# A change to a kernel

A Trainium2 kernel in raw Bass for eight cores. Each change is traced through the code before it is run; then its result is given, and at the end why.

## The inputs

From the reference program:

~~~python
D_MODEL = 1024
BATCH = 1
SEQ = 1024
DEPTH = 1
CHUNK = 64
MEM_LEN = 256
Q_BLOCK = 128
FOX_HEADS = 8
FOX_HEAD_DIM = 64
FOX_WIDTH = FOX_HEADS * FOX_HEAD_DIM
FORGET_BIAS = 2.0
SSM_GROUP = 16
SSM_WIDTH = 512
SSM_GROUPS = SSM_WIDTH // SSM_GROUP
SSM_STATE = 64
DT_MIN = 1e-3
DT_MAX = 1e-1
CA_HEADS = 8
CA_HEAD_DIM = 64
CA_WIDTH = CA_HEADS * CA_HEAD_DIM
CA_LEFT_CHUNKS = 8
CA_BAND = (CA_LEFT_CHUNKS + 1) * CHUNK
REL_MIN = -(CHUNK - 1)
REL_MAX = 4 * CHUNK
N_REL = REL_MAX - REL_MIN + 1
N_BRANCH = 3
XA_HEADS = 4
XA_HEAD_DIM = D_MODEL // XA_HEADS
D_FF = 2816
CONV_WIDTH = 3
DN_ALPHA = (2 * DEPTH) ** 0.25
DN_BETA = (8 * DEPTH) ** -0.25
LN_EPS = 1e-5
NEG_INF = -1e30
_SPLITS = (FOX_WIDTH, FOX_WIDTH, FOX_WIDTH, FOX_HEADS, SSM_WIDTH,
           CA_WIDTH, CA_WIDTH, CA_WIDTH, D_MODEL, D_MODEL, D_MODEL)
N_IN = sum(_SPLITS)
kernel_name = "hybrid_fox_s5_chunkattn_deepnorm"
~~~

The reference program's inputs, by name, type and shape, before any split over the cores:

~~~text
x: float32 [1, 1024, 1024]
mem: float32 [1, 256, 1024]
w_in: float32 [1, 1024, 6664]
b_in: float32 [1, 6664]
ssm_lambda_re: float32 [1, 32, 64]
ssm_lambda_im: float32 [1, 32, 64]
ssm_log_dt: float32 [1, 32]
ssm_b_re: float32 [1, 32, 64, 16]
ssm_b_im: float32 [1, 32, 64, 16]
ssm_c_re: float32 [1, 32, 16, 64]
ssm_c_im: float32 [1, 32, 16, 64]
ssm_d: float32 [1, 512]
ca_rel_bias: float32 [1, 8, 320]
w_fox_o: float32 [1, 512, 1024]
w_ssm_glu: float32 [1, 512, 2048]
w_ca_o: float32 [1, 512, 1024]
w_o: float32 [1, 1024, 1024]
xa_wq: float32 [1, 1024, 1024]
xa_wkv: float32 [1, 1024, 2048]
xa_wo: float32 [1, 1024, 1024]
ffn_w_up: float32 [1, 1024, 5632]
ffn_conv_w: float32 [1, 3, 2816]
ffn_conv_b: float32 [1, 2816]
ffn_w_down: float32 [1, 2816, 1024]
ln_g: float32 [1, 3, 1024]
ln_b: float32 [1, 3, 1024]
~~~

## The kernel

This version passes the check below. Parts that the changes do not touch are left out, as marked.

~~~python
from contextlib import ExitStack
import concourse.bass as bass
from concourse import mybir
F32 = mybir.dt.float32
F32R = mybir.dt.float32r
BF16 = mybir.dt.bfloat16
ALU = mybir.AluOpType
ACT = mybir.ActivationFunctionType
AXX = mybir.AxisListType.X
CORES = 8
P = 128
D = 1024
S = 1024
KD = D // P
HALF = 512
HD = 64
HEADS = 8
PAIRS = HEADS // 2
QN = S // CORES
HALO = 2
OWN = QN + HALO
NX = S + HALO
PRIOR = NX - OWN
NPB = PRIOR // P
K0 = HALO
# ... lines 26 to 30 left out
XH_HEADS = 4
FF_TILES = 22
# ... lines 33 to 38 left out
TWO_PI = 6.283185307179586
RND = 12582912.0
PI_A = 6.28125
PI_B = 1014.0 / 2 ** 19
PI_C = TWO_PI - PI_A - PI_B
ST = 16
NPRM = 17
VN = 132
PC = 4 * 256
# ... lines 48 to 51 left out
SLOT0, N_SLOTS = {}, 0
# ... lines 53 to 55 left out
NA = SLOT0["fq"]
RAW_A = 2
RING = 4
PAIR_LIST = []
# ... lines 60 to 68 left out
for _m, (_name, _j, _) in enumerate(PAIR_LIST):
    PAIR0.setdefault(_name, _m)
# ... lines 71 to 81 stand in the diff
    place, gate = {n: n % RAW_A for n in range(NA)}, {}
    free = [(-1, b) for b in range(8)] + sorted((m, b) for b, m in EXTRA_HOMES)
    for n in range(NA, N_SLOTS):
# ... lines 85 to 87 left out
HOME, HOME_GATE = homes()
def pair_bank(m):
    name, j, _ = PAIR_LIST[m]
# ... lines 91 to 95 left out
PAIR_BANK = [pair_bank(m) for m in range(len(PAIR_LIST))]
# ... lines 97 to 99 left out
def emptied_count(m):
    act = PAIR_LIST[m][0] in ACT_EMPTIES
    return sum((PAIR_LIST[k][0] in ACT_EMPTIES) == act for k in range(m + 1))
# ... lines 103 to 111 stand in the diff
    BLOCKS += [(SLOT0["fv"] + _s, "fv", _s, b) for b in range(8)]
for _s in range(2):
    BLOCKS += [(SLOT0["ck"] + _s, "ck", 2 * _s + f, c) for f in range(2) for c in range(2)]
for _s in range(2):
    BLOCKS += [(SLOT0["cv"] + _s, "cv", _s, b) for b in range(6)]
FIRST = {}
# ... lines 118 to 124 stand in the diff
TABLE_GROUPS = ST // 2
TURN_AFTER = {FIRST[SLOT0["fk"] + 1] + _h: range(4 * _h, 4 * _h + 4) for _h in range(2)}
G_AFTER = {}
for _t, _b in enumerate([1, 1, 2, 2, 3, 3] + [4, 4, 5, 6, 7, 8, 9, 10, 10, 11]):
# ... lines 129 to 134 left out
_fill = STAGE_PAIRS["gs"][1:] + STAGE_PAIRS["glu"] + STAGE_PAIRS["gate"] + STAGE_PAIRS["foxo"][:2]
FILL_COUNT = (N_UNITS - 1) * [1] + [4]
# ... lines 137 to 144 stand in the diff
def unit_width(u):
    kind, h = UNITS[u]
# ... lines 147 to 156 left out
def hybrid_layer(nc, xT, x_own, memT, w_slots, w_ff, b_ff, b_cols, su_bias, valid_u, valid_k, fox_halo_mask,
                 ca_mask, ca_halo_mask, halo_on, g_row, b_row, back_count, lam_re, lam_im, log_dt, b_re, b_im, c_re, c_im,
                 ssm_d, rel, rel_halo, conv, ln_cols, cum_scratch, out):
    with ExitStack() as ctx:
        sem = lambda name: ctx.enter_context(nc.semaphore(name))
        base, KB = 16512, 1024
        def at(name, kb, cols, dt=F32):
            return nc.alloc_sbuf_tensor_at(name, [P, cols], dt, offset=base + int(kb * KB))
        XH, XL = at("XH", 0, KD * NX, F32R), at("XL", 32.25, KD * NX, F32R)
        WH, WL = at("WH", 80.5, RING * PC, F32R), at("WL", 96.5, RING * PC, F32R)
        KTF, VF = at("KTF", 112.5, PAIRS * S), at("VF", 128.5, 8 * HALF)
        KTC, VC = at("KTC", 144.5, PAIRS * CAK), at("VC", 155.5, 6 * HALF)
        VT = at("VT", 167.5, ST * 2 * VN)
# ... lines 170 to 182 stand in the diff
        HT_ = at("HORNER", 164, 2 * ST * NPB)
        IDN, ONES = at("IDN", 184, P), at("ONES", 184.5, P)
        IDB, CMB = at("IDB", 185, P, BF16), at("CMB", 185.25, P, BF16)
        BC, WARM = at("BC", 185.5, 52), at("WARM", 185.71875, 1)
        CONV, LNC = at("CONV", 185.75, FF_TILES * 4), at("LNC", 186.125, 4 * KD)
        DC = at("DC", 186.375, 8)
        MX = at("MX", 186.5, 8)
        UOWN = at("UOWN", 186.5625, PAIRS * OWN)
        PRM = at("PRM", 188.625, ST * NPRM)
        SP = at("SP", 189.75, 24 * ST)
        BT, CT = at("BT", 191.25, 4 * 256), at("CT", 195.25, ST * 64)
        BP = at("BP", 199.25, 2 * 512)
# ... lines 195 to 201 stand in the diff
        P4, HH = at("P4", 203.375, 4 * OWN), at("HH", 205.4375, 4 * OWN)
        RAWS = [at(f"RAW{b}", kb, 2048) for b, kb in enumerate(
# ... lines 204 to 208 left out
        HT = at("HT", 48.25, 2 * P)
# ... lines 210 to 223 left out
        SXH, HTX = at("SXH", 41.25, MEM), at("HTX", 42.25, 2 * 8)
# ... lines 225 to 232 left out
        PS = ctx.enter_context(nc.psum_tensor("PS", [P, 8 * HALF], F32))
        bank = lambda b: PS[:, b * HALF:(b + 1) * HALF]
        v3 = lambda t, k, n: t[:, :].rearrange("p (k n) -> p k n", k=k)
        v4 = lambda t, k, c, n: t[:, :].rearrange("p (k c n) -> p k c n", k=k, c=c)
        xh, xl = v3(XH, KD, NX), v3(XL, KD, NX)
# ... lines 238 to 244 left out
        utok = v3(UTOK, NPB, HALF)
        pair_out = lambda m, w=OWN: bank(PAIR_BANK[m])[:, 0:2 * w].rearrange("p (f n) -> p f n", f=2)
        def wh(q):
            return WH[:, ring_place(q) * PC:(ring_place(q) + 1) * PC]
# ... lines 249 to 255 stand in the diff
        sub_hi, sub_lo = sem("su_bias_hi"), sem("su_bias_lo")
# ... lines 257 to 263 stand in the diff
        ff_done, cum_out = sem("forget_logits_done"), sem("cum_stored")
        blk_done, blk_free = sem("block_done"), sem("block_copied")
        bt_turned, bt_copied = sem("bt_turned"), sem("bt_copied")
        mags, tt_ready, tt_turned, tj_copied = (sem("magnitudes"), sem("table_ready"), sem("table_turned"),
                                                sem("table_copied"))
        g_done, g_mult, g_used, h0 = sem("g_done"), sem("g_mult"), sem("g_used"), sem("start_state")
        bu, turned, yadd, scanned, back, h_ready, ch, y_done = (
            sem("scan_" + n) for n in ("bu", "turned", "yadd", "scanned", "back", "state", "ch", "y_done"))
        xres_loaded = sem("own_x_loaded")
        qbd_ready = sem("q_halo_ready")
        glu_sig = sem("glu_sigmoid")
        masks_in, halo_in, halo_ready, ca_ready = (sem("chunk_masks_loaded"), sem("halo_bias_loaded"),
                                                   sem("halo_bias_ready"), sem("ca_bias_ready"))
        mb_fox = [sem("fox_rows0"), sem("fox_rows1")]
        mb_ca = [sem("ca_bias0"), sem("ca_bias1")]
        s_ready, s_sum, nmax, exp_done, rsum, p_ready = (sem("att_" + n) for n in (
            "scores", "summed", "nmax", "exp", "rsum", "p_ready"))
        t_ready, t_copied, ht_copied, pv, o_copied = (sem("att_" + n) for n in (
            "turned", "t_copied", "halo_cols", "pv", "o_copied"))
        ffs, ffa, cum_ready, b_ready = (sem("forget_logs"), sem("forget_softplus"), sem("cum_ready"),
                                        sem("b_matrices"))
        y_act = sem("ssm_gelu")
        merged, mem_loaded = sem("merged"), sem("mem_loaded")
        dv = sem("dve_chain")
        lns = [{n: sem(f"ln{k}_{n}") for n in ("mean", "centred", "squared", "var", "veps", "sqrt", "rstd",
                                               "normed0", "normed", "scaled0",
                                               "scaled", "masked")} for k in range(2)]
        ln3 = {n: sem("ln3_" + n) for n in ("params", "turned", "copied", "stats", "step", "sqrt", "ready",
                                              "normed", "scaled", "shifted")}
        xa = {n: sem("xa_" + n) for n in ("q_halo", "s", "max", "nmax", "exp", "rsum", "p", "t", "copied",
                                          "halo_cols", "pv", "out")}
        conv_step, gelu_done = sem("conv_step"), sem("gelu_done")
        out_stored = sem("out_stored")
        spv = lambda j: SP[:, ST * j:ST * j + ST]
        def last_block(n):
            return FIRST.get(n + 1, N_BLOCKS) - 1
        def split_hi(act, q):
            n, h = divmod(q, 2)
            if h == 0:
                act.wait_ge(raw[HOME[n]], 16 * loads_before(n))
                if q >= RING:
# ... lines 305 to 315 stand in the diff
            if PAIR_BEFORE[m] is not None:
                eng.wait_ge(*emptied(PAIR_BEFORE[m]))
        def wait_loaded(pe, m):
            for n in sorted({q // 2 for q in PAIR_PIECE[m]}):
                pe.wait_ge(raw[HOME[n]], 16 * loads_before(n))
        def wait_pair(eng, m):
            eng.wait_ge(pair_done, m + 1)
        def pe_pair(pe, m, x, ready=None):
            dst = pair_out(m)
# ... lines 325 to 327 left out
            for f in range(2):
                for k in range(nk):
                    if ready and f == 0 and k % 4 == 0:
                        pe.wait_ge(*ready(k // 4))
                    w = raw_piece(PAIR_PIECE[m][k // 4])
# ... lines 333 to 346 stand in the diff
                    p0 = {"u": P * b, "fv": K0 + P * b, "cv": CA0 + (64 + P * (b - 1) if b else 0)}[kind]
                    w = slice(kk * 256, kk * 256 + 256)
                    for x_, w_ in ((xh, wh), (xh, wl), (xl, wh)):
                        mm = pe.matmul(dst[:, 0:256], x_[:, k, p0:p0 + P], w_(q)[:, w],
# ... lines 351 to 372 stand in the diff
                act.activation(dst, src[:, 0:256], ACT.Copy).then_inc(blk_free, 1)
            else:
                dst, n, scale, col = {"o": (uown[:, a, :], OWN, 1.0, "su"),
                                      "fk": (ktf[:, a, HALF * b:HALF * b + HALF], HALF, 0.125, "fk"),
                                      "ck": (ktc[:, a, CK_CHUNK * b:CK_CHUNK * (b + 1)], CK_CHUNK, 0.125,
                                             "ck")}[kind]
                c = B_COL[col] + a
                act.activation(dst, src[:, 0:n], ACT.Identity, bias=BC[:, c:c + 1],
                               scale=scale).then_inc(blk_free, 1)
        def pe_prior(pe, t):
# ... lines 383 to 389 stand in the diff
                               start=True, stop=True)
            mm.then_inc(g_done, 1)
        def dve_prior(dve, t):
            g = bank(4 + t % 2)[:, 0:64 * NPB].rearrange("p (n c) -> p n c", c=32)
# ... lines 394 to 514 left out
        def pe_turn(pe, u, g):
# ... lines 516 to 519 left out
            src = prob_tile(u)
# ... lines 521 to 675 left out
        def act_ln_scale(act, which, x, y, w):
            ln = lns[which]
            act.wait_ge(ln["normed"], 1)
            for k in range(4, KD):
                act.activation(y[:, k, :], x[:, k, :], ACT.Identity, bias=ln_col(which, 1, k),
                               scale=ln_col(which, 0, k)).then_inc(ln["scaled"], 1)
# ... lines 682 to 729 left out
        def act_x_turn(act, u):
            src = bank(XT_BANK[u % 2])[:, 0:2 * P].rearrange("p (b q) -> p b q", q=P)
# ... lines 732 to 768 left out
        def pe_down(pe, m):
            wait_banks(pe, m)
            wait_loaded(pe, m)
            dst = bank(PAIR_BANK[m])[:, 0:256]
# ... lines 773 to 803 left out
        def act_rows(act):
# ... lines 805 to 807 left out
            for j in range(4):
                act.activation(quarter(YT, j), quarter(YT, j), ACT.Identity, bias=stat(6),
                               scale=stat(4)).then_inc(ln3["normed"], 1)
        def pool_rows(pool):
            pool.wait_ge(ln3["params"], 32)
# ... lines 813 to 817 left out
        @block.sync
# ... lines 819 to 827 stand in the diff
                    for h in range(2):
                        wait_lo(sp_, 2 * (NA - RAW_A + HOME[n]) + h)
                elif HOME[n] < 4:
                    sp_.wait_ge(blk_done, last_block(NA - 2) + 1)
                else:
                    sp_.wait_ge(blk_done, N_BLOCKS)
# ... lines 834 to 850 stand in the diff
                sp_.dma_start(out[:, j * 256:(j + 1) * 256], quarter(YT, j)).then_inc(out_stored, 16)
# ... lines 852 to 859 stand in the diff
            pool.memset(ONES[:, :], 1.0 / D)
# ... lines 861 to 865 left out
            pool.affine_select(out=IDB[:, :], in_=IDB[:, :], compare_op=ALU.not_equal, fill=1.0,
# ... lines 867 to 874 stand in the diff
                pool_scan(pool, k)
# ... lines 876 to 885 left out
            pool.wait_ge(blk_done, N_BLOCKS)
# ... lines 887 to 928 left out
            for h in range(XH_HEADS):
# ... lines 930 to 932 left out
                src = HTX[:, :].rearrange("p (b q h) -> p b q h", q=HALO, h=XH_HEADS)
                pool.tensor_copy(ptx[:, h % 2, :, 0:HALO], src[:, :, :, h]).then_inc(xa["halo_cols"], 1)
            pool.wait_ge(xa["s"], XH_HEADS + 1)
            for dst, src in ((GROW, g_row), (BROW, b_row)):
                pool.dma_start(dst[:, :], src.partition_broadcast(P)).then_inc(ln3["params"], 16)
            pool_ln_end(pool, 1, rt, OWN)
            pool_rows(pool)
# ... lines 940 to 974 stand in the diff
            act.activation(FFE[0:8, :], FFE[0:8, :], ACT.Ln, bias=DC[0:8, 5:6]).then_inc(ffa, 1)
            def copy_bt():
                for c in range(2):
                    act.wait_ge(bt_turned, c + 1)
                    act.activation(BT[:, c * HALF:(c + 1) * HALF], bank(6 + c), ACT.Copy).then_inc(bt_copied, 1)
            def copy_table(n):
# ... lines 981 to 995 stand in the diff
            act.activation(UOWN[:, :], UOWN[:, :], ACT.Gelu_apprx_tanh).then_inc(y_act, 1)
            def after_pair(m):
                stage, j, _ = PAIR_LIST[m]
# ... lines 999 to 1064 left out
                               ACT.Gelu_apprx_tanh).then_inc(gelu_done, 1)
            act.activation(WARM[:, :], DC[:, 5:6], ACT.Sqrt)
# ... lines 1067 to 1085 stand in the diff
                            mm = pe.transpose(bank(6 + c)[:, i * P:(i + 1) * P],
                                              BP[:, q * 512 + t * P:q * 512 + (t + 1) * P], IDN[:, :])
                        mm.then_inc(bt_turned, 1)
                pe_block(pe, j)
                for n in TURN_AFTER.get(j, ()):
# ... lines 1091 to 1097 stand in the diff
                    for i in range(4):
                        mm = pe.transpose(bank(4 + n % 4)[:, i * P:(i + 1) * P],
# ... lines 1100 to 1140 left out
            def memory_pair(m):
                dst = pair_out(m, 256)
# ... lines 1143 to 1184 left out
        def _(dve):
            count = {"su": 0, "dv": 0}
            def link(ins):
                count["su"] += 1
                ins.then_inc(su, 1)
                dve.wait_ge(su, count["su"])
            def chain(ins):
                count["dv"] += 1
                ins.then_inc(dv, 1)
                dve.wait_ge(dv, count["dv"])
            v = spv
            E = lambda c, m: PRM[:, :].rearrange("p (t n) -> p t n", n=NPRM)[:, :, 8 * c + m]
            Eb = lambda c, m, n: PRM[:, :].rearrange("p (t n) -> p t n", n=NPRM)[
# ... lines 1198 to 1245 stand in the diff
                link(TT(v(16), v(16), v(17), ALU.add))
# ... lines 1247 to 1253 stand in the diff
            TT(v(16), v(3), v(3), ALU.mult)
            link(TT(v(17), v(1), v(1), ALU.mult))
# ... lines 1256 to 1269 left out
            for c, (x1, x2, op) in enumerate(((br, bi, ALU.subtract), (bi, br, ALU.add))):
                TT(t3(BTMP[:, 0:256]), x2, gb(20), ALU.mult)
                link(TT(t3(BBAR[:, c * 256:(c + 1) * 256]), x1, gb(19), ALU.mult))
                for g in range(2):
                    r = slice(64 * g, 64 * g + 64)
                    TT(BP[r, c * 512:(c + 1) * 512].rearrange("p (t c) -> p t c", t=16)[
                        :, :, 16 * g:16 * g + 16],
                       t3(BBAR[r, c * 256:(c + 1) * 256]), t3(BTMP[r, 0:256]), op)
                    link(TS(CT[r, :].rearrange("p (t q c) -> p t q c", t=16, q=2)[
# ... lines 1279 to 1291 stand in the diff
                for m in range(8):
# ... lines 1293 to 1298 left out
                    link(TT(vt[:, :, 0, n0:n0 + n], tmp(0), tmp(1), ALU.subtract))
# ... lines 1300 to 1305 stand in the diff
                TT(table[:, :, 1, :], magnitude, vt[:, :, 1, 0:P], ALU.mult).then_inc(tt_ready, 1)
            def forget_sums():
                link(TS(FFB[0:8, :], FFB[0:8, :], 0.0, None, ALU.min))
# ... lines 1309 to 1312 left out
                TT(FFE[0:8, :], FFE[0:8, :], VK8[0:8, :], ALU.add).then_inc(cum_ready, 1)
            def start_state():
# ... lines 1315 to 1320 left out
                dve.wait_ge(g_used, ST)
# ... lines 1322 to 1332 left out
                for n in range(1, NPB):
# ... lines 1334 to 1337 left out
                    TT(v(9), v(9), v(10), ALU.subtract)
# ... lines 1339 to 1349 stand in the diff
                        start_state()
# ... lines 1351 to 1362 stand in the diff
                if stage in ACT_EMPTIES:
# ... lines 1364 to 1369 left out
                if stage == "glu":
# ... lines 1371 to 1374 left out
                    STT(tg[:, j % 2, 1, :], t, 1.0, ps[:, 0, :], ALU.add, ALU.mult).then_inc(pr_dve, 1)
# ... lines 1376 to 1434 left out
            for i, m in enumerate(STAGE_PAIRS["up"]):
# ... lines 1436 to 1439 left out
                for n in range(3):
                    x_ = ps[:, 0, 2 - n:2 - n + QN]
# ... lines 1442 to 1453 left out
def kernel(**inputs):
# ... lines 1455 to 1461 left out
    part = {n: (w_in[:, a:b], b_in[a:b]) for n, a, b in
# ... lines 1463 to 1474 left out
    for name, count in STAGES:
        if name == "glu":
            pieces += [piece(glu, 0, halves(j, D)) for j in range(KD)]
        elif name in ("gs", "gate"):
            pieces += [piece(mats["gate"], k, span(j + (4 if name == "gs" or j >= 4 else 0)))
                       for j in range(count) for k in (0, 4)]
        elif name in ("foxo", "cao"):
# ... lines 1482 to 1488 left out
    w_slots = np.stack(pieces).reshape(N_SLOTS, 2, P, PC).transpose(0, 2, 1, 3).reshape(N_SLOTS, P, 2 * PC)
# ... lines 1490 to 1502 left out
        "back_count": np.tile(np.arange(P - 1, -1, -1, dtype=f32), (P, 1)),
# ... lines 1504 to 1528 left out
            "valid_k": np.tile(hide(token[K0:] >= 0), (HEADS, 1)),
# ... lines 1530 to 1542 left out
~~~

## The check

Each version is built for the chip and then run in the instruction-level simulator with its race detector on. The run must end, and the outputs must be finite and agree with the reference within bounds. A version can fail by a data race, a semaphore race, a deadlock, NaN or inf, wrong values, a read of memory that it has not written, or a refusal by the build. The simulator fills memory that was never written with NaN and refuses most reads of bytes that still belong to an earlier tile. The race detector takes semaphore waits and drains, with what follows from them, as order. Queue order serves between TensorE's matmuls and transposes, except in the row-tile case below; on another engine it does not order a compute instruction's write after an earlier compute instruction's read, whatever the distance. It also counts as data races, when nothing orders them, two engines on one PSUM bank and 32-partition quadrant, reads included; two matmuls from different row tiles of one tiling mode into one bank and quadrant; and two Pool instructions in which different Q7 cores both read or both write the same 16 partitions, the cores being counted from each operand's start partition. A wait on an engine's compute instruction covers its earlier compute instructions. Most reads of SBUF or PSUM bytes last written under another tensor's name are refused, padding included.

## Change 1, to the kernel above

~~~diff
--- before.py
+++ after.py
@@ -71,11 +71,8 @@
 PAIR_PIECE = {m: pcs for m, (_, _, pcs) in enumerate(PAIR_LIST)}
 STAGE_PAIRS = {n: [m for m, (s, _, _) in enumerate(PAIR_LIST) if s == n] for n, _ in STAGES[5:]}
 SLOT_END = {q // 2: m for m, pcs in PAIR_PIECE.items() for q in pcs}
-LO_POOL = [2, 3]
 def ring_place(q):
     return q % RING
-def lo_count(q):
-    return sum((k in LO_POOL) == (q in LO_POOL) for k in range(q + 1))
 EXTRA_HOMES = ((8, PAIR0["km"] - 1), (9, PAIR0["km"] - 1), (10, PAIR0["km"] - 1), (11, PAIR0["km"] - 1),
                (12, PAIR0["vl"]), (13, PAIR0["xo"]))
 def homes():
@@ -103,9 +100,11 @@
 T_BANK = (2, 6)
 X_BANK, XT_BANK, XV_BANK = (0, 1, 4, 5, 6), (7, 6), (0, 1)
 CK_CHUNK = CAK // 2
-BLOCKS = []
-for _s in range(2):
-    BLOCKS += [(_s, "u", _s, b) for b in range(NPB)] + [(_s, "o", 2 * _s + f, 0) for f in range(2)]
+BLOCKS = [(0, "u", 0, b) for b in range(NPB)] + [(f // 2, "o", f, 0) for f in range(4)]
+BLOCKS += [(1, "u", 1, b) for b in range(NPB)]
+OUTER = 6
+OWN0, U1 = NPB, NPB + 4
+SU_BLOCKS = len(BLOCKS)
 for _s in range(2):
     BLOCKS += [(SLOT0["fk"] + _s, "fk", 2 * _s + f, c) for f in range(2) for c in range(2)]
 for _s in range(2):
@@ -118,7 +117,12 @@
 for _j, (_s, _, _, _) in enumerate(BLOCKS):
     FIRST.setdefault(_s, _j)
 N_BLOCKS = len(BLOCKS)
-EARLY_BLOCKS = 2
+SPLIT_AFTER = {FIRST.get(_s + 1, N_BLOCKS) - 1: _s for _s in range(1, NA)}
+SPLIT_AFTER[U1 + 2] = 0
+def block_bank(j):
+    return j if j < OUTER else (j - OUTER) % 4
+def bank_before(j):
+    return max((i for i in range(j) if block_bank(i) == block_bank(j)), default=None)
 SCAN_LAG = 3
 XRES_TILES = 4
 assert KD * OWN <= XRES_TILES * 2 * VN
@@ -137,8 +141,10 @@
 assert len(FILL_COUNT) == N_UNITS and sum(FILL_COUNT) == len(_fill)
 FILL = [_fill[sum(FILL_COUNT[:u]):sum(FILL_COUNT[:u + 1])] for u in range(N_UNITS)]
 B_COL = {"fk": 0, "ck": 4, "fv": 8, "cv": 12, "su": 16, "fq": 20, "cq": 24, "gate": 28}
-N_SMALL = 15
-EXP_STEP, SIN_STEP = 4, 15
+N_SMALL = 12
+EXP_STEP, SIN_STEP = 3, 14
+FFC = 40
+X_AHEAD = 5
 def gate_tile(m):
     stage, j, _ = PAIR_LIST[m]
     return KD + 2 * j if stage == "gs" or j >= 4 else 2 * j
@@ -170,13 +176,13 @@
         XRAW = at("XRAW", 112.5, KD * NX)
         TT_ = at("TT", 120.5, ST * 2 * P)
         DBL = at("DBL", 128.5, 2 * ST * 64)
-        BTMP = at("BTMP", 136.5, 256)
+        BTMP = at("BTMP", 181.5, 256)
         TJ = at("TJ", 128.5, ST * 2 * P)
         BRAW, CRAW, BBAR = at("BRAW", 167.5, 512), at("CRAW", 169.5, 512), at("BBAR", 171.5, 512)
         FFB, FFE = at("FFB", 173.5, S), at("FFE", 177.5, S)
         UTOK = at("UTOK", 144.5, NPB * HALF)
-        WFFH, WFFL = at("WFFH", 159, KD * P, F32R), at("WFFL", 163, KD * P, F32R)
-        MG_ = at("MAGS", 159, ST * P)
+        WF = at("WF", 159, KD * FFC, F32R)
+        MG_ = at("MAGS", 136.5, ST * P)
         R12 = at("R12", 159, 2 * ST * 2 * NPB)
         ZZ = at("ZZ", 161, 2 * ST * NPB)
         SS = at("SS", 162.5, 2 * ST * NPB)
@@ -195,7 +201,7 @@
         GT = at("GT", 203.25, 2 * 448)
         VK8 = at("VK8", 203.25, S)
         VROW, SUB = at("VROW", 203.25, PRIOR), at("SUB", 191.25, HALF)
-        VROWR, SUBH, SUBL = at("VROWR", 138, PRIOR, F32R), at("SUBH", 193.25, HALF, F32R), at("SUBL", 141.5, HALF, F32R)
+        VROWR, SUBH, SUBL = at("VROWR", 161, PRIOR, F32R), at("SUBH", 193.25, HALF, F32R), at("SUBL", 164.5, HALF, F32R)
         BACKN = at("BACKN", 167, P)
         WFF = at("WFF", 207.25, 64)
         T4, YG = at("T4", 199.25, 4 * OWN), at("YG", 201.3125, 4 * OWN)
@@ -249,7 +255,7 @@
         def wl(q):
             return WL[:, ring_place(q) * PC:(ring_place(q) + 1) * PC]
         def loads_before(n):
-            return sum(HOME[k] == HOME[n] for k in range(n + 1))
+            return sum(HOME[k] == HOME[n] for k in range(1, n + 1))
         def raw_piece(q):
             return RAWS[HOME[q // 2]][:, q % 2 * PC:(q % 2 + 1) * PC]
         params, wff_loaded, sub_loaded = sem("params_loaded"), sem("ff_weights_loaded"), sem("su_bias_loaded")
@@ -257,7 +263,8 @@
         xraw = [sem(f"x_loaded{k}") for k in range(KD)]
         x_hi, x_lo, wff_hi, wff_lo = sem("x_hi"), sem("x_lo"), sem("ff_hi"), sem("ff_lo")
         raw = [sem(f"w_loaded{b}") for b in range(len(RAWS))]
-        w_hi, w_lo, w_lo_pool = sem("w_hi"), sem("w_lo"), sem("w_lo_pool")
+        w0_hi, w0_lo, w_hi, w_lo = sem("w_first_hi"), sem("w_first_lo"), sem("w_hi"), sem("w_lo")
+        rates, ff_lo = sem("rates_loaded"), sem("forget_remainders")
         pair_done, pr_act, pr_dve = sem("pair_done"), sem("pair_emptied_by_act"), sem("pair_emptied_by_dve")
         pool_set, wff_clear, consts = sem("pool_set"), sem("ff_weights_cleared"), sem("consts_built")
         su, sa = sem("setup_dve"), sem("setup_act")
@@ -305,11 +312,12 @@
                     act.wait_ge(blk_done, last_block(n - RING // 2) + 1)
             act.activation(wh(q), raw_piece(q), ACT.Copy).then_inc(w_hi, 1)
         def split_lo(eng, q):
-            eng.wait_ge(w_hi, q + 1)
-            eng.tensor_tensor(wl(q), raw_piece(q), wh(q).bitcast(F32),
-                              ALU.subtract).then_inc(w_lo_pool if q in LO_POOL else w_lo, 1)
+            eng.wait_ge(w_hi, q - 1)
+            eng.tensor_tensor(wl(q), raw_piece(q), wh(q).bitcast(F32), ALU.subtract).then_inc(w_lo, 1)
         def wait_lo(eng, q):
-            eng.wait_ge(w_lo_pool if q in LO_POOL else w_lo, lo_count(q))
+            eng.wait_ge(w_lo, q - 1)
+        wf = v3(WF, KD, FFC)
+        w0_slice = lambda t, k: t(k // 4)[:, k % 4 * 256:k % 4 * 256 + 256]
         def emptied(m):
             return (pr_act if PAIR_LIST[m][0] in ACT_EMPTIES else pr_dve), emptied_count(m)
         def wait_banks(eng, m):
@@ -333,14 +341,50 @@
                     c0 = k % 4 * 256 + f * P
                     mm = pe.matmul(dst[:, f, :], w[:, c0:c0 + P], x[:, k, :], start=(k == 0), stop=(k == nk - 1))
             mm.then_inc(pair_done, 1)
+        def pe_su_bias(pe, j):
+            _, _, a, b = BLOCKS[j]
+            for part in (SUBH, SUBL):
+                mm = pe.matmul(bank(block_bank(j))[:, 0:256], VROWR[32:33, P * b:P * b + P],
+                               part[32:33, 256 * a:256 * a + 256], start=False, stop=(part is SUBL))
+            mm.then_inc(blk_done, 1)
+        def pe_first(pe):
+            pe.wait_ge(wff_lo, 1)
+            for k in range(KD):
+                pe.wait_ge(x_lo, k + 1)
+                for x_ in (xh, xl):
+                    for t in range(2):
+                        mm = pe.matmul(bank(6 + t)[0:FFC, :], wf[:, k, :],
+                                       x_[:, k, K0 + t * HALF:K0 + (t + 1) * HALF],
+                                       start=(k == 0 and x_ is xh), stop=(k == KD - 1 and x_ is xl))
+                if k == KD - 1:
+                    mm.then_inc(ff_done, 1)
+                pe.wait_ge(w0_lo, k + 1)
+                for b in range(OUTER):
+                    for x_, w_ in ((xh, wh), (xh, wl), (xl, wh)):
+                        pe.matmul(bank(b)[:, 0:256], x_[:, k, P * b:P * b + P], w0_slice(w_, k),
+                                  start=(k == 0 and x_ is xh and w_ is wh), stop=False)
+            pe.wait_ge(sub_hi, 2)
+            pe.wait_ge(sub_lo, 1)
+            for j in range(OUTER):
+                pe_su_bias(pe, j)
+        def pe_own(pe, j):
+            s, _, a, _ = BLOCKS[j]
+            if j == OWN0 + 2:
+                pe.wait_ge(raw[HOME[1]], 16)
+            pe.wait_ge(blk_free, bank_before(j) + 1)
+            for k in range(KD):
+                w = raw_piece(2 * s + k // 4)
+                c0 = k % 4 * 256 + a % 2 * P
+                mm = pe.matmul(bank(block_bank(j))[:, 0:OWN], w[:, c0:c0 + P],
+                               XRAW[:, k * NX + PRIOR:(k + 1) * NX], start=(k == 0), stop=(k == KD - 1))
+            mm.then_inc(blk_done, 1)
         def pe_block(pe, j):
             s, kind, a, b = BLOCKS[j]
-            if j == FIRST[s]:
+            if j == (U1 if s == 1 else FIRST[s]):
                 for q in (2 * s, 2 * s + 1):
                     wait_lo(pe, q)
-            if j >= 4:
-                pe.wait_ge(blk_free, j - 3)
-            dst = bank(j % 4)
+            pe.wait_ge(blk_free, bank_before(j) + 1)
+            dst = bank(block_bank(j))
             for k in range(KD):
                 q, kk = 2 * s + k // 4, k % 4
                 if kind in ("u", "fv", "cv"):
@@ -351,22 +395,19 @@
                                        start=(k == 0 and x_ is xh and w_ is wh),
                                        stop=(k == KD - 1 and x_ is xl and kind != "u"))
                 else:
-                    p0, n = {"o": (PRIOR, OWN), "fk": (K0 + HALF * b, HALF),
+                    p0, n = {"fk": (K0 + HALF * b, HALF),
                              "ck": (CA0 + CK_CHUNK * b, CK_CHUNK)}[kind]
                     w = slice(kk * 256 + a % 2 * P, kk * 256 + a % 2 * P + P)
                     for i, (w_, x_) in enumerate(((wh, xh), (wh, xl), (wl, xh))):
                         mm = pe.matmul(dst[:, 0:n], w_(q)[:, w], x_[:, k, p0:p0 + n],
                                        start=(k == 0 and i == 0), stop=(k == KD - 1 and i == 2))
             if kind == "u":
-                pe.wait_ge(sub_hi, 2)
-                pe.wait_ge(sub_lo, 1)
-                for part in (SUBH, SUBL):
-                    mm = pe.matmul(dst[:, 0:256], VROWR[32:33, P * b:P * b + P], part[32:33, 256 * a:256 * a + 256],
-                                   start=False, stop=(part is SUBL))
-            mm.then_inc(blk_done, 1)
+                pe_su_bias(pe, j)
+            else:
+                mm.then_inc(blk_done, 1)
         def act_block(act, j):
             s, kind, a, b = BLOCKS[j]
-            src = bank(j % 4)
+            src = bank(block_bank(j))
             act.wait_ge(blk_done, j + 1)
             if kind in ("u", "fv", "cv"):
                 dst = {"u": utok, "fv": vf, "cv": vc}[kind][:, b, 256 * a:256 * a + 256]
@@ -383,7 +424,7 @@
             pe.wait_ge(tj_copied, TABLE_GROUPS)
             if t >= 2:
                 pe.wait_ge(g_used, t - 1)
-            pe.wait_ge(blk_free, 2 * (NPB + 2))
+            pe.wait_ge(blk_free, SU_BLOCKS)
             for c in range(2):
                 mm = pe.matmul(bank(4 + t % 2)[:, c * 32 * NPB:(c + 1) * 32 * NPB],
                                TJ[:, (2 * t + c) * P:(2 * t + c + 1) * P], utok[:, :, 32 * t:32 * t + 32],
@@ -819,9 +860,13 @@
         def _(sp_):
             def load(n):
                 if n < NA:
-                    if n >= RAW_A:
+                    if n == RAW_A:
+                        sp_.wait_ge(w0_lo, KD)
+                    elif n > RAW_A:
                         for h in range(2):
                             wait_lo(sp_, 2 * (n - RAW_A) + h)
+                    if n in (RAW_A, RAW_A + 1):
+                        sp_.wait_ge(blk_done, OWN0 + 2 * (n - RAW_A) + 2)
                 elif HOME_GATE[n] >= 0:
                     sp_.wait_ge(pair_done, HOME_GATE[n] + 1)
                 elif HOME[n] < RAW_A:
@@ -834,17 +879,10 @@
                 sp_.dma_start(RAWS[HOME[n]][:, :], w_slots[n]).then_inc(raw[HOME[n]], 16)
             for k in range(KD):
                 sp_.dma_start(XRAW[:, k * NX:(k + 1) * NX], xT[k]).then_inc(xraw[k], 16)
-            for n in range(2):
-                load(n)
-            small = ((SP[:, 0:16], lam_re), (SP[:, 16:32], lam_im), (SP[:, 32:48], log_dt),
-                     (BRAW[:, 0:256], b_re), (BRAW[:, 256:512], b_im),
-                     (CRAW[:, 0:256], c_re), (CRAW[:, 256:512], c_im),
-                     (DC[:, 0:4], ssm_d), (DC[0:8, 4:5], b_ff), (DC[:, 6:7], halo_on), (BC[:, :], b_cols),
-                     (CONV[:, :], conv), (LNC[:, :], ln_cols), (BACKN[:, :], back_count), (VK8[0:8, :], valid_k))
-            assert len(small) == N_SMALL
-            for dst, src in small:
-                sp_.dma_start(dst, src).then_inc(params, 16)
-            for n in range(2, N_SLOTS):
+                c0 = k * 256
+                sp_.dma_start(RAWS[HOME[0]][:, c0:c0 + 256], w_slots[0][:, c0:c0 + 256]).then_inc(xraw[k], 16)
+            sp_.wait_ge(xraw[X_AHEAD], 32)
+            for n in range(1, N_SLOTS):
                 load(n)
             for j in range(4):
                 sp_.wait_ge(ln3["shifted"], j + 1)
@@ -852,8 +890,7 @@
             sp_.wait_ge(out_stored, 64)
         @block.gpsimd
         def _(pool):
-            pool.memset(WFFH[:, :].bitcast(F32), 0.0)
-            pool.memset(WFFL[:, :].bitcast(F32), 0.0).then_inc(wff_clear, 1)
+            pool.memset(WF[:, :].bitcast(F32), 0.0).then_inc(wff_clear, 1)
             pool.memset(IDN[:, :], 0.0)
             pool.memset(IDB[:, :], 0.0)
             pool.memset(CMB[:, :], 0.0)
@@ -867,8 +904,15 @@
                                base=0, pattern=[[-1, P]], channel_multiplier=1)
             pool.affine_select(out=CMB[:, :], in_=CMB[:, :], compare_op=ALU.is_ge, fill=NEG,
                                base=0, pattern=[[-1, P]], channel_multiplier=1).then_inc(consts, 1)
-            for q in LO_POOL:
-                split_lo(pool, q)
+            small = ((DC[0:8, 4:5], b_ff), (BC[:, :], b_cols), (BACKN[:, :], back_count),
+                     (DC[:, 6:7], halo_on), (VK8[0:8, :], valid_k),
+                     (BRAW[:, 0:256], b_re), (BRAW[:, 256:512], b_im),
+                     (CRAW[:, 0:256], c_re), (CRAW[:, 256:512], c_im),
+                     (DC[:, 0:4], ssm_d), (CONV[:, :], conv), (LNC[:, :], ln_cols))
+            assert len(small) == N_SMALL
+            pool.wait_ge(xraw[X_AHEAD], 32)
+            for dst, src in small:
+                pool.dma_start(dst, src).then_inc(params, 16)
             pool.wait_ge(cum_ready, 1)
             pool.dma_start(cum_scratch, FFE[0:8, :]).then_inc(cum_out, 16)
             for k in range(ST + 1):
@@ -940,35 +984,42 @@
         @block.scalar
         def _(act):
             act.dma_start(WFF[:, :], w_ff).then_inc(wff_loaded, 16)
+            for dst, src in ((SP[:, 0:16], lam_re), (SP[:, 16:32], lam_im), (SP[:, 32:48], log_dt)):
+                act.dma_start(dst, src).then_inc(rates, 16)
             act.dma_start(VROW[32:33, :], valid_u).then_inc(sub_loaded, 16)
             act.dma_start(SUB[32:33, :], su_bias).then_inc(sub_loaded, 16)
             act.wait_ge(wff_loaded, 16)
             act.wait_ge(wff_clear, 1)
-            act.activation(v3(WFFH, KD, P)[:, :, 0:8], v3(WFF, KD, 8), ACT.Copy).then_inc(wff_hi, 1)
+            act.activation(wf[:, :, 0:8], v3(WFF, KD, 8), ACT.Copy).then_inc(wff_hi, 1)
             for k in range(KD):
-                act.wait_ge(xraw[k], 16)
+                act.wait_ge(xraw[k], 32)
                 act.activation(xh[:, k, :], XRAW[:, k * NX:(k + 1) * NX], ACT.Copy).then_inc(x_hi, 1)
-            for q in range(RING):
-                split_hi(act, q)
+                act.activation(w0_slice(wh, k), w0_slice(raw_piece, k), ACT.Copy).then_inc(w0_hi, 1)
+                if k == 0:
+                    act.wait_ge(rates, 48)
+                    act.activation(spv(4), spv(2), ACT.Exp).then_inc(sa, 1)
+                elif k == 1:
+                    act.wait_ge(su, EXP_STEP)
+                    act.activation(spv(6), spv(5), ACT.Exp).then_inc(sa, 1)
+                    act.activation(spv(23), spv(5), ACT.Exp, scale=float(P)).then_inc(sa, 1)
+                elif k == 4:
+                    act.wait_ge(su, SIN_STEP)
+                    act.activation(spv(11), spv(9), ACT.Sin)
+                    act.activation(spv(12), spv(10), ACT.Sin).then_inc(sa, 1)
             act.wait_ge(sub_loaded, 32)
             act.activation(SUBH[32:33, :], SUB[32:33, :], ACT.Copy).then_inc(sub_hi, 1)
-            act.wait_ge(x_lo, KD)
             act.activation(VROWR[32:33, :], VROW[32:33, :], ACT.Copy).then_inc(sub_hi, 1)
+            for q in range(2, RING):
+                split_hi(act, q)
+            for j in range(OWN0):
+                act_block(act, j)
             act.wait_ge(params, 16 * N_SMALL)
-            act.activation(spv(4), spv(2), ACT.Exp).then_inc(sa, 1)
-            act.wait_ge(su, EXP_STEP)
-            act.activation(spv(6), spv(5), ACT.Exp).then_inc(sa, 1)
-            act.activation(spv(23), spv(5), ACT.Exp, scale=float(P)).then_inc(sa, 1)
-            act.wait_ge(ff_done, 1)
+            for j in range(OWN0, U1):
+                act_block(act, j)
             for t in range(ST):
                 ex = act.activation(MG_[:, t * P:(t + 1) * P], BACKN[:, :], ACT.Exp,
                                     scale=spv(5)[:, t:t + 1])
             ex.then_inc(mags, 1)
-            for j in range(EARLY_BLOCKS):
-                act_block(act, j)
-            act.wait_ge(su, SIN_STEP)
-            act.activation(spv(11), spv(9), ACT.Sin)
-            act.activation(spv(12), spv(10), ACT.Sin).then_inc(sa, 1)
             act.wait_ge(ffs, 3)
             act.activation(FFE[0:8, :], FFE[0:8, :], ACT.Exp, scale=-1.0).then_inc(ffa, 1)
             act.wait_ge(ffa, 1)
@@ -981,15 +1032,16 @@
                 g = TABLE_GROUPS - 1 - n
                 act.wait_ge(tt_turned, n + 1)
                 act.activation(TJ[:, g * HALF:(g + 1) * HALF], bank(4 + n % 4), ACT.Copy).then_inc(tj_copied, 1)
-            for j in range(EARLY_BLOCKS, N_BLOCKS):
-                s = BLOCKS[j][0]
+            for j in range(U1, N_BLOCKS):
+                s = SPLIT_AFTER.get(j)
                 if j == FIRST[SLOT0["fk"]]:
+                    act.wait_ge(b_ready, 1)
                     copy_bt()
                 if j == FIRST[SLOT0["fk"] + 1]:
                     for n in range(TABLE_GROUPS):
                         copy_table(n)
                 act_block(act, j)
-                if j == last_block(s):
+                if s is not None:
                     for q in range(2 * s + RING, min(2 * s + RING + 2, 2 * NA)):
                         split_hi(act, q)
             act.wait_ge(y_done, PAIRS)
@@ -1067,19 +1119,15 @@
             act_rows(act)
         @block.tensor
         def _(pe):
-            pe.wait_ge(wff_lo, 1)
-            for k in range(KD):
-                pe.wait_ge(x_lo, k + 1)
-                for i, (w_, x_) in enumerate(((WFFH, xh), (WFFH, xl), (WFFL, xh))):
-                    for t in range(2):
-                        mm = pe.matmul(bank(4 + t), w_[:, k * P:(k + 1) * P],
-                                       x_[:, k, K0 + t * HALF:K0 + (t + 1) * HALF],
-                                       start=(k == 0 and i == 0), stop=(k == KD - 1 and i == 2))
-            mm.then_inc(ff_done, 1)
-            for j in range(N_BLOCKS):
+            pe_first(pe)
+            pe_block(pe, OUTER)
+            for j in range(OWN0, U1):
+                pe_own(pe, j)
+            for j in range(U1, N_BLOCKS):
                 if j == FIRST[SLOT0["fk"]]:
                     pe.wait_ge(consts, 1)
                     pe.wait_ge(b_ready, 1)
+                    pe.wait_ge(ffs, 2)
                     for c in range(2):
                         for i in range(4):
                             t, q = divmod(4 * c + i, 2)
@@ -1091,7 +1139,6 @@
                     g = TABLE_GROUPS - 1 - n
                     if n == 0:
                         pe.wait_ge(tt_ready, 1)
-                        pe.wait_ge(ffs, 2)
                         pe.wait_ge(bt_copied, 2)
                     elif n >= 4:
                         pe.wait_ge(tj_copied, n - 3)
@@ -1198,48 +1245,28 @@
                 :, :, 8 * c + m:8 * c + m + 1].to_broadcast([P, ST, n])
             TT, TS, STT = dve.tensor_tensor, dve.tensor_scalar, dve.scalar_tensor_tensor
             dve.wait_ge(wff_hi, 1)
-            TT(v3(WFFL, KD, P)[:, :, 0:8], v3(WFF, KD, 8), v3(WFFH, KD, P)[:, :, 0:8].bitcast(F32),
-               ALU.subtract).then_inc(wff_lo, 1)
-            for k in range(KD):
-                dve.wait_ge(x_hi, k + 1)
-                TT(xl[:, k, :], XRAW[:, k * NX:(k + 1) * NX], xh[:, k, :].bitcast(F32),
-                   ALU.subtract).then_inc(x_lo, 1)
-            for q in range(RING):
-                if q not in LO_POOL:
-                    split_lo(dve, q)
-            dve.wait_ge(sub_hi, 1)
-            dve.wait_ge(x_lo, KD)
-            TT(SUBL[32:33, :], SUB[32:33, :], SUBH[32:33, :].bitcast(F32), ALU.subtract).then_inc(sub_lo, 1)
-            link(dve.memset(DC[:, 5:6], 1.0))
-            dve.wait_ge(params, 16 * N_SMALL)
-            link(TS(BC[:, 0:8], BC[:, 0:8], 0.125, None, ALU.mult))
-            TS(BC[:, 28:52], BC[:, 28:52], 0.5, None, ALU.mult)
-            link(TS(v(3), v(0), -1e-4, None, ALU.min))
-            dve.wait_ge(sa, 1)
-            link(TT(v(5), v(3), v(4), ALU.mult))
-            assert count["su"] == EXP_STEP, count
-            link(TT(v(7), v(1), v(4), ALU.mult))
-            link(TS(v(8), v(7), 1.0 / TWO_PI, RND, ALU.mult, ALU.add))
-            link(TS(v(8), v(8), -RND, None, ALU.add))
-            link(STT(v(9), v(8), -PI_A, v(7), ALU.mult, ALU.add))
-            link(STT(v(9), v(8), -PI_B, v(9), ALU.mult, ALU.add))
-            link(STT(v(9), v(8), -PI_C, v(9), ALU.mult, ALU.add))
-            link(TS(v(9), v(9), 0.5, -1.5707963, ALU.mult, ALU.max))
-            link(TS(v(9), v(9), 1.5707963, None, ALU.min))
-            link(STT(v(10), v(9), -1.0, v(9), ALU.mult, ALU.max))
-            link(TS(v(10), v(10), -1.0, 1.5707963267948966, ALU.mult, ALU.add))
-            link(TS(v(10), v(10), 0.0, None, ALU.max))
-            assert count["su"] == SIN_STEP, count
-            dve.wait_ge(ff_done, 1)
-            for t in range(2):
-                TS(FFB[0:8, t * HALF:(t + 1) * HALF], bank(4 + t)[0:8, :], DC[0:8, 4:5], None,
-                   ALU.add).then_inc(ffs, 1)
-            dve.wait_ge(ffs, 2)
-            STT(FFE[0:8, :], FFB[0:8, :], -1.0, FFB[0:8, :], ALU.mult, ALU.max).then_inc(ffs, 1)
-            dve.wait_ge(sa, 4)
-            link(TT(v(13), v(11), v(11), ALU.mult))
-            link(TS(E(0, 0), v(13), -2.0, 1.0, ALU.mult, ALU.add))
-            link(STT(E(1, 0), v(11), 2.0, v(12), ALU.mult, ALU.mult))
+            TT(wf[:, :, 32:40], v3(WFF, KD, 8), wf[:, :, 0:8].bitcast(F32), ALU.subtract).then_inc(wff_lo, 1)
+            def rates_in():
+                link(dve.memset(DC[:, 5:6], 1.0))
+                dve.wait_ge(rates, 48)
+                link(TS(v(3), v(0), -1e-4, None, ALU.min))
+                dve.wait_ge(sa, 1)
+                link(TT(v(5), v(3), v(4), ALU.mult))
+                assert count["su"] == EXP_STEP, count
+            def angles():
+                link(TT(v(7), v(1), v(4), ALU.mult))
+                link(TS(v(8), v(7), 1.0 / TWO_PI, RND, ALU.mult, ALU.add))
+                link(TS(v(8), v(8), -RND, None, ALU.add))
+                link(STT(v(9), v(8), -PI_A, v(7), ALU.mult, ALU.add))
+                link(STT(v(9), v(8), -PI_B, v(9), ALU.mult, ALU.add))
+                link(STT(v(9), v(8), -PI_C, v(9), ALU.mult, ALU.add))
+            def half_angles():
+                link(TS(v(9), v(9), 0.5, -1.5707963, ALU.mult, ALU.max))
+                link(TS(v(9), v(9), 1.5707963, None, ALU.min))
+                link(STT(v(10), v(9), -1.0, v(9), ALU.mult, ALU.max))
+                link(TS(v(10), v(10), -1.0, 1.5707963267948966, ALU.mult, ALU.add))
+                link(TS(v(10), v(10), 0.0, None, ALU.max))
+                assert count["su"] == SIN_STEP, count
             def unit(c, s):
                 TT(v(16), c, c, ALU.mult)
                 link(TT(v(17), s, s, ALU.mult))
@@ -1247,7 +1274,56 @@
                 link(TS(v(16), v(16), -0.5, 1.5, ALU.mult, ALU.add))
                 TT(c, c, v(16), ALU.mult)
                 link(TT(s, s, v(16), ALU.mult))
-            unit(E(0, 0), E(1, 0))
+            def first_step():
+                dve.wait_ge(sa, 4)
+                link(TT(v(13), v(11), v(11), ALU.mult))
+                link(TS(E(0, 0), v(13), -2.0, 1.0, ALU.mult, ALU.add))
+                link(STT(E(1, 0), v(11), 2.0, v(12), ALU.mult, ALU.mult))
+                unit(E(0, 0), E(1, 0))
+            def doubled(m):
+                c, s = E(0, m - 1), E(1, m - 1)
+                TT(v(16), c, c, ALU.mult)
+                link(TT(v(17), s, s, ALU.mult))
+                TT(E(0, m), v(16), v(17), ALU.subtract)
+                link(STT(E(1, m), c, 2.0, s, ALU.mult, ALU.mult))
+                unit(E(0, m), E(1, m))
+            for k in range(KD):
+                dve.wait_ge(x_hi, k + 1)
+                TT(xl[:, k, :], XRAW[:, k * NX:(k + 1) * NX], xh[:, k, :].bitcast(F32),
+                   ALU.subtract).then_inc(x_lo, 1)
+                dve.wait_ge(w0_hi, k + 1)
+                TT(w0_slice(wl, k), w0_slice(raw_piece, k), w0_slice(wh, k).bitcast(F32),
+                   ALU.subtract).then_inc(w0_lo, 1)
+                if k == 0:
+                    rates_in()
+                elif k == 2:
+                    angles()
+                elif k == 3:
+                    half_angles()
+                elif k == 5:
+                    first_step()
+                elif k == 6:
+                    doubled(1)
+            dve.wait_ge(sub_hi, 1)
+            TT(SUBL[32:33, :], SUB[32:33, :], SUBH[32:33, :].bitcast(F32), ALU.subtract).then_inc(sub_lo, 1)
+            for q in range(2, RING):
+                split_lo(dve, q)
+            doubled(2)
+            dve.wait_ge(ff_done, 1)
+            dve.wait_ge(params, 16 * N_SMALL)
+            for t in range(2):
+                dve.tensor_copy(FFE[0:8, t * HALF:(t + 1) * HALF],
+                                bank(6 + t)[32:40, :]).then_inc(ff_lo, 1)
+            dve.wait_ge(ff_lo, 2)
+            for t in range(2):
+                STT(FFB[0:8, t * HALF:(t + 1) * HALF], bank(6 + t)[0:8, :], DC[0:8, 4:5],
+                    FFE[0:8, t * HALF:(t + 1) * HALF], ALU.add, ALU.add).then_inc(ffs, 1)
+            dve.wait_ge(ffs, 2)
+            STT(FFE[0:8, :], FFB[0:8, :], -1.0, FFB[0:8, :], ALU.mult, ALU.max).then_inc(ffs, 1)
+            for m in range(3, 8):
+                doubled(m)
+            link(TS(BC[:, 0:8], BC[:, 0:8], 0.125, None, ALU.mult))
+            TS(BC[:, 28:52], BC[:, 28:52], 0.5, None, ALU.mult)
             link(TT(v(14), v(6), E(0, 0), ALU.mult))
             link(TS(v(14), v(14), -1.0, None, ALU.add))
             link(TT(v(15), v(6), E(1, 0), ALU.mult))
@@ -1279,13 +1355,6 @@
                                 :, :, c, 16 * g:16 * g + 16],
                             t3(CRAW[r, c * 256:(c + 1) * 256]), 1.0 - 2.0 * c, None, ALU.mult))
             dve.engine_nop().then_inc(b_ready, 1)
-            for m in range(1, 8):
-                c, s = E(0, m - 1), E(1, m - 1)
-                TT(v(16), c, c, ALU.mult)
-                link(TT(v(17), s, s, ALU.mult))
-                TT(E(0, m), v(16), v(17), ALU.subtract)
-                link(STT(E(1, m), c, 2.0, s, ALU.mult, ALU.mult))
-                unit(E(0, m), E(1, m))
             def phases():
                 dve.memset(vt[:, :, 0, 0:1], 1.0)
                 link(dve.memset(vt[:, :, 1, 0:1], 0.0))
@@ -1300,6 +1369,7 @@
                     TT(tmp(0), wr, Eb(1, m, n), ALU.mult)
                     link(TT(tmp(1), wi, Eb(0, m, n), ALU.mult))
                     link(TT(vt[:, :, 1, n0:n0 + n], tmp(0), tmp(1), ALU.add))
+            def table_rows():
                 dve.wait_ge(mags, 1)
                 table, magnitude = v4(TT_, ST, 2, P), v3(MG_, ST, P)
                 TT(table[:, :, 0, :], magnitude, vt[:, :, 0, 0:P], ALU.mult)
@@ -1339,11 +1409,11 @@
                     link(TT(v(11), v(11), v(12), ALU.add))
                     TT(v(21), v(9), s(0)[:, :, n], ALU.add)
                     link(TT(v(22), v(11), s(1)[:, :, n], ALU.add))
-                dve.wait_ge(blk_free, 2 * (NPB + 2))
+                dve.wait_ge(blk_free, SU_BLOCKS)
                 TS(uown[:, :, 0:HALO], uown[:, :, 0:HALO], DC[:, 6:7], None, ALU.mult).then_inc(h0, 1)
             forget_sums()
-            for j in range(N_BLOCKS):
-                s = BLOCKS[j][0]
+            for j in range(U1, N_BLOCKS):
+                s = SPLIT_AFTER.get(j)
                 for t in G_AFTER.get(j, ()):
                     dve_prior(dve, t)
                     if t == ST - 1:
@@ -1351,12 +1421,15 @@
                 k = SCAN_AFTER.get(j)
                 if k is not None:
                     dve_scan(dve, k)
-                if j == last_block(s):
+                if s is not None:
                     for q in range(2 * s + RING, min(2 * s + RING + 2, 2 * NA)):
                         split_lo(dve, q)
                     if s == 0:
                         dve.wait_ge(cum_out, 16)
+                        dve.wait_ge(blk_done, U1)
                         phases()
+                    elif s == 1:
+                        table_rows()
             def after_pair(m):
                 stage, j, _ = PAIR_LIST[m]
                 two = slice(2 * j, 2 * j + 2)
~~~

### Trace

1. The hunks, in order.
 - Constants: `LO_POOL` and `lo_count` go. `BLOCKS` becomes seven `u` blocks of half 0, four `o` blocks, then seven `u` blocks of half 1. New: `OUTER`=6, `OWN0`=7, `U1`=11, `SU_BLOCKS`=18, `SPLIT_AFTER`, `block_bank`, `bank_before`.
 - `N_SMALL` 12, `EXP_STEP` 3, `SIN_STEP` 14, `FFC` 40, `X_AHEAD` 5.
 - SBUF: `BTMP` to 181.5, `WF` at 159 replaces `WFFH` and `WFFL`, `MAGS` to 136.5, `VROWR` to 161, `SUBL` to 164.5.
 - Semaphores: `w0_hi`, `w0_lo`, `rates`, `ff_lo` are new; `w_lo_pool` goes. `loads_before` counts from slot 1.
 - PE: `pe_first` on banks 0-7, `pe_su_bias`, `pe_own` reading `XRAW` and `raw_piece` directly.
 - Sync, Pool and ACT queues: slot 0 loaded by slices on `xraw[k]`, small loads moved to Pool, rates to ACT, ACT blocks reordered.
 - DVE: set-up spread among the split steps; `phases` and `table_rows` separated; loops start at `U1`.

2. Slot 0 loads. Each `xraw[k]` gets 16 from `xT[k]` and 16 from the weight slice; ACT waits for 32, the full sum, so no partial count serves. Slot 2 goes to RAW0 and increments `raw[HOME[0]]` for the first time; `loads_before(2)` counts k=2 only, giving 16. Slot 1 gives 16 on RAW1, slot 3 gives 32. The counts agree.

3. RAW reuse. Slot 2 waits `w0_lo` 8 and `blk_done` 7+0+2=9, which covers `pe_own` 7 and 8, both on slot 0. Slot 3 waits `w_lo` 1 and 2 plus `blk_done` 11, which covers own blocks 9 and 10. Closed.

4. Could the ACT/DVE set-up deadlock? After k=0 ACT does the first Exp (`sa` 1). DVE `rates_in` links three times, so `su`=3 and ACT at k=1 passes. `angles` adds six (9), `half_angles` five (14), done at DVE k=3. ACT waits for 14 at its k=4, and `x_hi` 4 and `w0_hi` 4 were already given, so DVE gets there. DVE at k=5 needs `sa` 4: 1+2+1=4. No cycle.

5. `WF`: 8·40·4 = 1280 bytes, 159 to 160.25. Pool clears it, ACT writes columns 0-7 after `wff_clear`, DVE writes 32-39 after `wff_hi`; columns 8-31 are zero. PE waits `wff_lo`. The outputs `[0:40]` on banks 6 and 7 are read from partitions 0 and 32. DVE copies 32:40 to SBUF `FFE` first, then the STT has one PSUM tensor, `FFE` and a pointer scalar, so only one PSUM tensor input, which the Trainium skill's PSUM page permits. `ff_lo` orders the copy.

6. `VROWR` is 896·4 = 3.5 KiB, 161 to 164.5; `SUBL` 164.5 to 166.5; `BACKN` starts at 167. No meeting among the early tensors. `BTMP` 181.5 to 182.5 follows `FFE`, which ends at 181.5.

7. PSUM banks. Blocks 0-5 take banks 0-5; block 6 takes bank 0 and `bank_before(6)`=0, so PE waits `blk_free` 1. Block 7: (7-6)%4=1, `bank_before`=1, wait 2. Block 10: bank 0, before it 6, wait 7. Block 11: bank 1, before it 7, wait 8. ACT copies blocks 0-6 after the q=2,3 splits, which need only the slot 1 load. No stall.

8. Ring. `SPLIT_AFTER[13]=0` lets ACT split q=4,5 after block 13. `FIRST[1]`=9, so `last_block(0)`=8 and `split_hi` waits `blk_done` 9, past the `u` blocks 0-6 that read ring places 0 and 1. Closed.

9. Lifetime of `XRAW`. Earlier its last reader was the split on DVE; now `pe_own` reads `XRAW[:, k * NX + PRIOR:(k + 1) * NX]` after some blocks were copied. Does anything overwrite it first? Its size is KD·NX = 8·1026 = 8208 words = 32832 bytes = 32.0625 KiB. From 112.5 it ends at 144.5625, not at 144.5. `UTOK = at("UTOK", 144.5, NPB * HALF)` starts 64 bytes before that end. The shared bytes are `XRAW` words 8192-8207 and `UTOK` columns 0-15.

10. Writers of those `UTOK` bytes. Block 0 is `(0, "u", 0, 0)`; `act_block` writes `utok[:, 0, 0:256]`, columns 0-255, all 128 partitions. It covers all 16 words.

11. Readers. For k=7 `pe_own` reads words 7·1026+896 = 8078 up to 8208, so 8192-8207 are its last 16 columns, the last 16 own tokens of the eighth contraction tile. Block 7 waits `blk_free` 2, so block 0's and block 1's copies are complete. The order is forced: `UTOK` has overwritten the bytes, and PE then reads them under `XRAW`'s name. No line reloads `XRAW`.

12. Is it a race instead? Block 0's write follows `blk_done` 1, which follows `x_lo` 8 and therefore the DVE and ACT reads of `XRAW`; `pe_own` is behind `blk_free`. All ordered, so the detector has nothing to report there; the access is a stale-tile read.

13. The other uses of the region. `phases` waits `blk_done` 11 before writing `DBL` over `XRAW`. `MAGS`, 136.5 to 144.5, is written by ACT after block 10's `blk_done`, so after all `pe_own` reads. `table_rows` reads it and gives `tt_ready` before `TJ` is copied over it. These hold; only the 64-byte tail is uncovered.

14. Weighing. The set-up counts, banks and RAW waits close. The tail overlap is met on every schedule at the first `o` block, k=7, before any table work. The forecast is a refused read of bytes that now belong to `UTOK`; without that refusal the own-token projection would be wrong in 16 columns.

Verdict before the run: it reads memory that it has not written, or goes out of bounds (chance of passing: 4 in 100).

### Result

The version read memory that it had not written, or went out of bounds.

~~~text
RuntimeError: Attempt to read data for sbuf tensor XRAW_58 (id: 15) accessed memory that's potentially conflicting with
  - UTOK_68 (line 170, 
~~~

## Trying a fix

Steps 9 to 11 found this fault: the refused read is of XRAW_58 (id: 15), and the conflicting tensor is UTOK_68, whose entry is cut after "line 170". UTOK needs a start at or above 144.5625; space up to WF at 159 allows it.

~~~diff
--- before.py
+++ after.py
@@ -181,5 +181,5 @@
         BRAW, CRAW, BBAR = at("BRAW", 167.5, 512), at("CRAW", 169.5, 512), at("BBAR", 171.5, 512)
         FFB, FFE = at("FFB", 173.5, S), at("FFE", 177.5, S)
-        UTOK = at("UTOK", 144.5, NPB * HALF)
+        UTOK = at("UTOK", 144.5625, NPB * HALF)
         WF = at("WF", 159, KD * FFC, F32R)
         MG_ = at("MAGS", 136.5, ST * P)
~~~

UTOK takes 14 KiB and now spans 144.5625 to 158.5625, so it starts exactly where XRAW ends and stops below WF and R12 at 159. The later KTC and VC copies still overlay it, likely after the last prior product. No count changes. The risk is a fault hidden behind the stopped run, in the reordered banks or in the reused table and parameter space. Chance of passing: 79 in 100.

The patched version passed the check.

The run confirms that moving `UTOK` by 64 bytes is enough for the check; the patched version was not run on a chip. The patch cures the fault, since `XRAW` and `UTOK` now share no byte. It adds no wait, keeps the whole change and gives up only 64 of the 512 free bytes below `WF`. That the last prior product precedes the `KTC` and `VC` copies was marked likely, as it rests on left-out lines.

## Why change 1 failed

The stated check gives the rule: most reads of bytes last written under another tensor's name are refused, `pe_own`'s among them. Before the change the same overlap did no harm. The own blocks read `xh` and `xl`, and the last reads of `XRAW` were the splits, finished (`x_lo`) before any block could be copied.

On a chip, the code's order makes `pe_own` take copied values in place of the last 16 own tokens of the eighth contraction tile, so the own projections would be wrong there (not run).

The trace in hindsight. Steps 9 to 11 decided it, and their numbers stand when recounted. Step 12's order argument, a stale read and not a race, agrees with the message. The patched version keeps all other lines, so the doubts of steps 2 to 8 and 13 about counts, ring, banks and `MAGS` are closed for the simulator.

To carry over. When a change adds a late reader of a staging buffer, compute that buffer's end from its exact size in bytes, here 32.0625 KiB and not 32, so that it ends at 144.5625 and not at 144.5, and compare that end with the start of each neighbour written before the new read.
